# A change to a kernel

A Trainium2 kernel in Tile for eight cores. Each change is traced through the code before it is run; then its result is given, and at the end why.

## The inputs

From the reference program:

~~~python
D_MODEL = 1024
BATCH = 1
SEQ = 512
DEPTH = 1
HEAD_DIM = 64
DILATED_GROUPS = ((128, 1), (512, 4), (2048, 16))
N_DIL = len(DILATED_GROUPS)
HEADS_PER_GROUP = 8
N_ATTN_HEADS = N_DIL * HEADS_PER_GROUP
ATTN_WIDTH = N_ATTN_HEADS * HEAD_DIM
ATTN_OUT_WIDTH = HEADS_PER_GROUP * HEAD_DIM
ATTN_BLOCK = 128
N_REL_BUCKETS = 32
REL_MAX_DISTANCE = 2048
D_INNER = 2 * D_MODEL
SSM_HEAD_DIM = 64
N_SSM_HEADS = D_INNER // SSM_HEAD_DIM
N_SSM_GROUPS = 4
HEADS_PER_SSM_GROUP = N_SSM_HEADS // N_SSM_GROUPS
D_STATE = 128
CONV_WIDTH = 4
SSD_CHUNK = 128
XBC_WIDTH = D_INNER + 2 * N_SSM_GROUPS * D_STATE
N_BRANCHES = 2
D_FF = -(-8 * D_MODEL // (3 * 256)) * 256
IN_PROJ_WIDTH = 3 * ATTN_WIDTH + D_INNER + XBC_WIDTH + N_SSM_HEADS + N_BRANCHES * D_MODEL
EPS = 1e-6
kernel_name = "hybrid_dilated_attn_ssd_gated_block"
_drawn_inputs = setup_float32
def setup_float32(seed: int = 0) -> dict:
    key = jax.random.key(0)
    ks = jax.random.split(key, 20)
    f32 = jnp.float32
    nrm = lambda k, shape, scale: jax.random.normal(k, shape, f32) * scale
    dt0 = jnp.exp(jax.random.uniform(ks[5], (DEPTH, N_SSM_HEADS), f32, math.log(1e-3), math.log(1e-1)))
    return {
        "x": nrm(ks[0], (BATCH, SEQ, D_MODEL), 1.0),
        "norm1_w": 1.0 + nrm(ks[1], (DEPTH, D_MODEL), 0.02),
        "w_in": nrm(ks[2], (DEPTH, D_MODEL, IN_PROJ_WIDTH), D_MODEL ** -0.5),
        "conv_w": nrm(ks[3], (DEPTH, CONV_WIDTH, XBC_WIDTH), CONV_WIDTH ** -0.5),
        "conv_b": nrm(ks[4], (DEPTH, XBC_WIDTH), 0.02),
        "dt_bias": dt0 + jnp.log(-jnp.expm1(-dt0)),
        "a_log": jnp.log(jax.random.uniform(ks[6], (DEPTH, N_SSM_HEADS), f32, 1.0, 16.0)),
        "d_skip": 1.0 + nrm(ks[7], (DEPTH, N_SSM_HEADS), 0.1),
        "ssm_norm_w": 1.0 + nrm(ks[8], (DEPTH, D_INNER), 0.02),
        "w_attn_branch": nrm(ks[9], (DEPTH, ATTN_OUT_WIDTH, D_MODEL), ATTN_OUT_WIDTH ** -0.5),
        "w_ssm_branch": nrm(ks[10], (DEPTH, D_INNER, D_MODEL), D_INNER ** -0.5),
        "w_out": nrm(ks[11], (DEPTH, D_MODEL, D_MODEL), D_MODEL ** -0.5),
        "norm2_w": 1.0 + nrm(ks[12], (DEPTH, D_MODEL), 0.02),
        "w_ffn_in": nrm(ks[13], (DEPTH, D_MODEL, 2 * D_FF), D_MODEL ** -0.5),
        "w_ffn_out": nrm(ks[14], (DEPTH, D_FF, D_MODEL), D_FF ** -0.5),
        "rel_bias": nrm(ks[15], (N_REL_BUCKETS, N_ATTN_HEADS), 0.5),
        "final_norm_w": 1.0 + nrm(ks[16], (D_MODEL,), 0.02),
    }
def setup_float32(seed=0):
    import zlib
    import numpy as np
    out = dict(_drawn_inputs(seed))
    spreads = {}
    factors = {'norm1_w': 3.174,
     'conv_b': 3.836,
     'ssm_norm_w': 5.367,
     'norm2_w': 4.333,
     'final_norm_w': 23.35,
     'd_skip': 41.698}
    for name, (base, spread) in spreads.items():
        noise = np.random.default_rng([zlib.crc32(name.encode()), seed]).standard_normal(out[name].shape)
        drawn = base * np.exp(spread * noise) if base else spread * noise
        out[name] = __import__('jax').numpy.asarray(drawn.astype(out[name].dtype))
    for name, factor in factors.items():
        out[name] = (out[name] * factor).astype(out[name].dtype)
    return out
def setup_inputs():
    return {k: jnp.asarray(v).astype(jnp.bfloat16) for k, v in setup_float32(0).items()}
~~~

## The kernel

This version passes the check below. Lines that stand in the diff are not repeated here, as marked.

~~~python
import numpy as np
import ml_dtypes
import concourse.bass as bass
from concourse import mybir
BF = mybir.dt.bfloat16
F32 = mybir.dt.float32
ACT = mybir.ActivationFunctionType
ALU = mybir.AluOpType
AX = mybir.AxisListType
EPS = 1e-6
ALL = ("core_a", "core_b", "hbm")
NEG = -1e30
def input_shard_spec():
    return {
        "w_attn_branch": (None, None, ALL),
        "w_ssm_branch": (None, None, ALL),
        "w_out": (None, None, ALL),
        "w_ffn_out": (None, None, ALL),
    }
def _bucket(d):
    d = np.asarray(d)
    df = np.maximum(d, 1).astype(np.float32)
    large = 16 + (np.log(df / np.float32(16)) / np.float32(np.log(2048 / 16)) * np.float32(16)).astype(np.int32)
    large = np.minimum(large, 31)
    return np.where(d < 16, d, large)
EW = 640
def _consts():
    i = np.arange(128)
    ident = (i[:, None] == i[None, :])
    flip = (i[:, None] + i[None, :] == 127)
    tri = (i[:, None] <= i[None, :])
    strict = (i[:, None] > i[None, :])
    ones = np.ones((128, 128))
    c = np.concatenate([ident, flip, tri, strict, ones], axis=1).astype(np.float32)
    oh = np.zeros((33, 3, EW), np.float32)
    s = 511 - np.arange(EW)
    for g, (window, dil) in enumerate(((128, 1), (512, 4), (2048, 16))):
        ok = (s >= 0) & (s % dil == 0) & (s <= window)
        b = _bucket(np.clip(s, 0, None))
        oh[b[ok], g, np.nonzero(ok)[0]] = 1.0
        oh[32, g, ~ok] = 1.0
    return c.astype(ml_dtypes.bfloat16), oh.reshape(33, 3 * EW).astype(ml_dtypes.bfloat16)
def kernel(tc, ins, outs):
    nc = tc.nc
    G8 = [list(range(8))]
    cst_np, oh_np = _consts()
    cst_d = nc.inline_tensor(cst_np, name="kc_cst")
    oh_d = nc.inline_tensor(oh_np, name="kc_oh")
    escr = nc.dram_tensor("kc_escr", [3, EW], BF)
    pid = nc.sync.partition_id()
    grp = pid // 2
    x = ins["x"]
    w_in = ins["w_in"]
    out = outs[0]
    wk = w_in[0, :, :].rearrange("(k p) c -> p k c", p=128)
    OQ, OK_, OV, OZ, OX, ODT, OG = 0, 1536, 3072, 4608, 6656, 9728, 9760
    from contextlib import ExitStack
    es = ExitStack()
    with es:
        es.enter_context(nc.allow_non_contiguous_dma(reason="parameter columns"))
        es.enter_context(nc.allow_low_precision(reason="bf16 operands"))
        P1 = es.enter_context(tc.sbuf_pool(name="p1", bufs=1))
        PS = es.enter_context(tc.psum_pool(name="ps", bufs=1))
        esA = ExitStack()
        PA = esA.enter_context(tc.sbuf_pool(name="pa", bufs=1))
        WA = esA.enter_context(tc.sbuf_pool(name="wa2", bufs=2))
        W2 = esA.enter_context(tc.sbuf_pool(name="w2", bufs=2))
        def sa(shape, dt, name, tag=None):
            return PA.tile(shape, dt, name=name, tag=tag or name)
        def sb(shape, dt, name):
            return P1.tile(shape, dt, name=name)
        def big(name, shape=(128, 512), dt=F32):
            return PS.tile(list(shape), dt, name=name, tag="big", bufs=5)
        def sm(name, shape=(128, 512), dt=F32):
            return PS.tile(list(shape), dt, name=name, tag="sm", bufs=3)
# ... lines 76 to 82 stand in the diff
        nc.vector.memset(wrm[:], 0.0)
        for t in range(4):
# ... lines 85 to 123 stand in the diff
        nhalf = sb([128, 4], F32, "nhalf")
        nc.gpsimd.memset(nhalf[:], -0.5)
        def rsqrt(dst, src_ap, n):
            nc.gpsimd.tensor_tensor(out=dst, in0=src_ap, in1=nhalf[:, 0:n], op=ALU.pow)
        ysnd = [sb([128, 258], BF, f"ysnd{t}") for t in range(4)]
        ybuf = [sb([128, 8, 258], BF, f"ybuf{t}") for t in range(4)]
        asnd = [sb([64, 128], BF, f"asnd{t}") for t in range(4)]
        abuf = [sb([64, 8, 128], BF, f"abuf{t}") for t in range(4)]
        msnd = [sb([128, 128], BF, f"msnd{t}") for t in range(4)]
# ... lines 133 to 144 stand in the diff
        sems = list(cc.sems)
        def allgather(dst, src):
# ... lines 147 to 155 stand in the diff
        pw = big("pw")
# ... lines 157 to 163 stand in the diff
            junk = W2.tile([128, 1024], BF, name="junk", tag="ot")
            if t < 3:
                nc.scalar.activation(out=junk[:], in_=x_sb[t][:], func=ACT.Square, accum_out=ssq[:, t:t + 1])
            else:
                nc.vector.tensor_tensor_reduce(out=junk[:], in0=x_sb[t][:], in1=x_sb[t][:], scale=1.0, scalar=0.0,
# ... lines 169 to 181 stand in the diff
        rs = sb([128, 4], F32, "rs")
        ms = sb([128, 4], F32, "ms")
        nc.vector.tensor_scalar(out=ms[:], in0=ssq[:], scalar1=4.0 / 1024, scalar2=4 * EPS, op0=ALU.mult, op1=ALU.add)
# ... lines 185 to 194 stand in the diff
            wm = wxs if m < 2 else wbc
            ps = big("psp")
# ... lines 197 to 214 stand in the diff
        dgl4 = W2.tile([128, 4, 128], BF, name="dgl4", tag="sg")
        for t in range(4):
            ts_ = slice(t * 128, (t + 1) * 128)
            dgh = dgh4[:, t, :]
            nc.scalar.activation(out=dgh, in_=ident, func=ACT.Copy, scale=rs[:, t:t + 1])
            dgl = dgl4[:, t, :]
            nc.vector.scalar_tensor_tensor(out=dgl, in0=ident, scalar=rs[:, t:t + 1], in1=dgh, op0=ALU.mult, op1=ALU.subtract)
        ps1 = proj_conv(1)
        for t in range(4):
            ts_ = slice(t * 128, (t + 1) * 128)
# ... lines 225 to 244 stand in the diff
        zs = [sa([128, 256], BF, f"zs{c}") for c in range(4)]
        dtr = sb([128, 4, 4], F32, "dtr")
        for c in range(4):
            ps = big("pst")
            for k in range(8):
                nc.tensor.matmul(ps[:, 0:452], xT[:, k, c * 128:(c + 1) * 128], wt[:, k, 0:452], start=(k == 0), stop=(k == 7))
            nc.vector.scalar_tensor_tensor(out=dtr[:, c, :], in0=ps[:, 192:196], scalar=rs[:, c:c + 1], in1=hpf[:, 0, :], op0=ALU.mult, op1=ALU.add)
            zt = WA.tile([128, 256], F32, name="zt")
            nc.scalar.activation(out=zt[:], in_=ps[:, 196:452], func=ACT.Tanh, scale=hr[:, c:c + 1])
            nc.vector.scalar_tensor_tensor(out=zs[c][:], in0=zt[:], scalar=1.0, in1=ps[:, 196:452], op0=ALU.add, op1=ALU.mult)
            nc.scalar.activation(out=vt[c][:], in_=ps[:, 0:192], func=ACT.Copy, scale=rs[:, c:c + 1])
        dtf = dtr[:].rearrange("p c h -> p (c h)")
        nabs = sb([128, 16], F32, "nabs")
        nc.vector.scalar_tensor_tensor(out=nabs[:], in0=dtf, scalar=-1.0, in1=dtf, op0=ALU.mult, op1=ALU.min)
        ex = sb([128, 20], F32, "ex")
        nc.scalar.activation(out=ex[:, 16:20], in_=hpf[:, 1, :], func=ACT.Exp)
        nc.scalar.activation(out=ex[:, 0:16], in_=nabs[:], func=ACT.Exp)
        nega = ex[:, 16:20]
        lnv = sb([128, 16], F32, "lnv")
        nc.scalar.activation(out=lnv[:], in_=ex[:, 0:16], func=ACT.Ln, bias=1.0)
        dt = sb([128, 4, 4], F32, "dt")
        nc.vector.scalar_tensor_tensor(out=dt[:].rearrange("p c h -> p (c h)"), in0=dtf, scalar=0.0, in1=lnv[:], op0=ALU.max, op1=ALU.add)
        dta = sb([128, 16], BF, "dta")
        nc.vector.scalar_tensor_tensor(out=dta[:].rearrange("p (c h) -> p c h", h=4), in0=dt[:], scalar=-1.0,
                                       in1=nega.unsqueeze(1).to_broadcast([128, 4, 4]), op0=ALU.mult, op1=ALU.mult)
        dec = sb([128, 3, 4, 4], F32, "dec")
        mva = sa([128, 4, 4, 128], BF, "mva", tag="wxs")
        mv = [mva[:, c, :, :] for c in range(4)]
        for c in range(4):
            (nc.vector if c == 0 else nc.gpsimd).tensor_tensor(
                out=mv[c], in0=tri.unsqueeze(1).to_broadcast([128, 4, 128]),
                in1=dta[:, 4 * c:4 * c + 4].unsqueeze(2).to_broadcast([128, 4, 128]), op=ALU.mult)
        dD = sa([128, 2, 128], BF, "dD")
        for h in range(4):
            t_, o_ = h // 2, 64 * (h % 2)
            nc.gpsimd.tensor_scalar(out=dD[:, t_, o_:o_ + 64], in0=ident[:, o_:o_ + 64], scalar1=hpf[:, 2, h:h + 1], scalar2=None, op0=ALU.mult)
        wg = sa([128, 8, 256], BF, "wg")
        for j in range(2):
            nc.sync.dma_start(out=wg[:, :, 128 * j:128 * j + 128], in_=wk[:, :, bass.ds(pid * 128 + (OG + 1024 * j), 128)])
        nwo = sb([128, 2], BF, "nwo")
        nc.sync.dma_start(out=nwo[:], in_=ins["ssm_norm_w"][0, bass.ds(pid * 256, 256)].rearrange("(p k) -> p k", k=2))
        w2o = sb([128, 1], BF, "w2o")
        nc.sync.dma_start(out=w2o[:], in_=ins["norm2_w"][0, bass.ds(pid * 128, 128)].rearrange("(p k) -> p k", k=1))
        ws = sb([128, 16, 128], BF, "ws")
        nc.sync.dma_start(out=ws[:].rearrange("p (s k) c -> p s k c", k=2), in_=ins["w_ssm_branch"][0, :, :].rearrange("(s p k) c -> p s k c", p=128, k=2))
        wa = sb([64, 8, 128], BF, "wa")
        nc.sync.dma_start(out=wa[:], in_=ins["w_attn_branch"][0, :, :].rearrange("(s p) c -> p s c", p=64))
        wo = sb([128, 8, 128], BF, "wo")
        nc.sync.dma_start(out=wo[:], in_=ins["w_out"][0, :, :].rearrange("(s p) c -> p s c", p=128))
        xo = sb([128, 4, 128], BF, "xo")
        nc.sync.dma_start(out=xo[:], in_=x[0, :, :].rearrange("(t p) c -> p t c", p=128)[:, :, bass.ds(pid * 128, 128)])
        wf = sb([128, 8, 704], BF, "wf")
# ... lines 297 to 303 stand in the diff
        fwo = sb([128, 128], BF, "fwo")
        nc.sync.dma_start(out=fwo[:], in_=ins["final_norm_w"][bass.ds(pid * 128, 128)].unsqueeze(0).to_broadcast([128, 128]))
        nwf = sb([128, 2], F32, "nwf")
        nc.gpsimd.tensor_copy(out=nwf[:], in_=nwo[:])
        w2f = sb([128, 1], F32, "w2f")
# ... lines 309 to 315 stand in the diff
            if i == 0:
                nc.vector.scalar_tensor_tensor(out=qT[0][:], in0=ps[:], scalar=0.125, in1=rb[:], op0=ALU.mult, op1=ALU.mult)
# ... lines 318 to 335 stand in the diff
        def s1(c):
            cs = slice(c * 128, (c + 1) * 128)
            pss = big("pseg")
            nc.tensor.matmul(pss[:], strict, mv[c].rearrange("p h i -> p (h i)"), start=True, stop=True)
            L = WA.tile([128, 4, 128], BF, name="L")
            nc.scalar.activation(out=L[:].rearrange("p h i -> p (h i)"), in_=pss[:], func=ACT.Exp)
            pst = sm("ptr", (128, 384), BF)
# ... lines 343 to 362 stand in the diff
            cs = slice(c * 128, (c + 1) * 128)
            bt, xdt, xw, M = S1[c]
            st_prev = states[-1]
            if c < 3:
                psn = sm("pstate")
                nc.tensor.matmul(psn[:, 0:256], bt[:], xw[:].rearrange("p h d -> p (h d)"), start=True, stop=True)
                st = WA.tile([128, 256], BF, name="st")
                if c == 0:
                    nc.vector.tensor_copy(out=st[:], in_=psn[:, 0:256])
                else:
                    std = WA.tile([128, 4, 64], F32, name="std")
                    nc.gpsimd.tensor_tensor(out=std[:], in0=st_prev[:].rearrange("p (h d) -> p h d", h=4),
                                            in1=dec[:, 2, c, :].unsqueeze(2).to_broadcast([128, 4, 64]), op=ALU.mult)
                    nc.vector.tensor_tensor(out=st[:], in0=psn[:, 0:256], in1=std[:].rearrange("p h d -> p (h d)"), op=ALU.add)
                states.append(st)
            psy = big("py")
            nc.tensor.matmul(psy[:, 0:128], xc[0][:, cs], dD[:, 0, :], start=True, stop=False)
            nc.tensor.matmul(psy[:, 128:256], xc[1][:, cs], dD[:, 1, :], start=False, stop=False)
            for h in range(4):
                nc.tensor.matmul(psy[:, 64 * h:64 * h + 64], M[:, h, :], xdt[:, h, :], start=False, stop=(h == 3 and c == 0))
            if c > 0:
                nc.tensor.matmul(psy[:, 256:512], CT[:, cs], st_prev[:], start=False, stop=True)
            yg = WA.tile([128, 256], BF, name="yg")
            if c > 0:
                tmp = WA.tile([128, 4, 64], F32, name="ytmp")
                nc.vector.tensor_tensor(out=tmp[:], in0=psy[:, 256:512].rearrange("p (h d) -> p h d", h=4),
                                        in1=dec[:, 0, c, :].unsqueeze(2).to_broadcast([128, 4, 64]), op=ALU.mult)
                nc.vector.tensor_tensor(out=tmp[:].rearrange("p h d -> p (h d)"), in0=psy[:, 0:256], in1=tmp[:].rearrange("p h d -> p (h d)"), op=ALU.add)
# ... lines 391 to 400 stand in the diff
            psT = sm("pyt", (128, 256), BF)
# ... lines 402 to 409 stand in the diff
            lo0 = max(0, 128 * (c - 1))
            widths = [128 * (c + 1) - lo0, 128 * (c + 1), 128 * (c + 1)]
            P = P2[:, c % 2, :]
            groups = [[0, 2], [1]] if c < 2 else [[0], [1], [2]]
            ng = len(groups)
            mx = WA.tile([128, 3], F32, name="mx")
            banks = []
            for b, gs in enumerate(groups):
                ps = big("pS")
                o = 0
                for g in gs:
                    if g < 2:
                        q_, k_, pr = qT[0], kT[0], slice(64 * g, 64 * g + 64)
                    else:
                        q_, k_, pr = qT[1], kT[1], slice(0, 64)
                    lo = lo0 if g == 0 else 0
                    w = widths[g]
                    hx = lo + 128 * (3 - c)
                    nc.tensor.matmul(ps[:, o:o + w], flip, HK[g][:, hx:hx + w], start=True, stop=False)
                    nc.tensor.matmul(ps[:, o:o + w], q_[pr, cs], k_[pr, lo:lo + w], start=False, stop=True)
                    o += w
                nc.vector.tensor_reduce(out=mx[:, b:b + 1], in_=ps[:, 0:o], axis=AX.X, op=ALU.max)
                banks.append((ps, o))
            nm = WA.tile([128, 1], F32, name="nm")
            nc.vector.tensor_reduce(out=nm[:], in_=mx[:, 0:ng], axis=AX.X, op=ALU.max, negate=True)
            den = WA.tile([128, 3], F32, name="den")
            off = 0
            for b, (ps, o) in enumerate(banks):
                nc.scalar.activation(out=P[:, off:off + o], in_=ps[:, 0:o], func=ACT.Exp, bias=nm[:, 0:1], accum_out=den[:, b:b + 1])
                off += o
            blocks = []
            off = 0
            for g in [g for gs in groups for g in gs]:
                lo = lo0 if g == 0 else 0
                for b in range(widths[g] // 128):
# ... lines 445 to 456 stand in the diff
            for b0 in range(0, nb, 4):
                b1 = min(nb, b0 + 4)
                pp = sm("pPT", (128, 512), BF)
                for i in range(b0, b1):
                    nc.tensor.transpose(pp[:, (i - b0) * 128:(i - b0 + 1) * 128], P[:, blocks[i][2]:blocks[i][2] + 128], ident)
                if b0 % 8 == 4:
                    nc.vector.tensor_copy(out=PT[:, b0 * 128:b1 * 128], in_=pp[:, 0:(b1 - b0) * 128])
# ... lines 464 to 470 stand in the diff
            for i, (g, kb, _) in enumerate(blocks):
                nc.tensor.matmul(pso[:, 0:64], PT[:, i * 128:(i + 1) * 128], vt[kb][:, 64 * g:64 * g + 64], start=(i == 0), stop=(i == nb - 1))
            o_ = WA.tile([128, 64], BF, name="o_")
            nc.scalar.activation(out=o_[:], in_=pso[:, 0:64], func=ACT.Copy, scale=rden[:])
            AT[c] = o_
        def a4(c):
            pat = sm("paT", (64, 128), BF)
            nc.tensor.transpose(pat[:], AT[c][:], ident)
            nc.vector.tensor_copy(out=asnd[c][:], in_=pat[:])
            allgather(abuf[c], asnd[c])
        def gates(c):
            ps = big("psg")
            for k in range(8):
                nc.tensor.matmul(ps[:, 0:256], xT[:, k, c * 128:(c + 1) * 128], wg[:, k, :], start=(k == 0), stop=(k == 7))
            nc.scalar.activation(out=gt[c], in_=ps[:, 0:256], func=ACT.Tanh, scale=hr[:, c:c + 1])
        MS, MT_, HT_, UT_ = {}, {}, {}, {}
        h1a = sa([128, 4, 128], F32, "h1a", tag="oh")
# ... lines 488 to 494 stand in the diff
            nc.vector.tensor_scalar(out=gm2[:], in0=gm[:], scalar1=1.0 / 512, scalar2=EPS, op0=ALU.mult, op1=ALU.add)
            gr = W2.tile([128, 4], F32, name="gr")
            rsqrt(gr[:], gm2[:], 4)
            psS = big("pSS")
            for g in range(4):
# ... lines 500 to 505 stand in the diff
                nc.vector.scalar_tensor_tensor(out=S[:], in0=psS[:, g * 128:(g + 1) * 128], scalar=gr[:, g:g + 1], in1=S[:], op0=ALU.mult, op1=ALU.add)
            nc.vector.scalar_tensor_tensor(out=S[:], in0=gt[t][:, 128:256], scalar=1.0, in1=S[:], op0=ALU.add, op1=ALU.mult)
            MS[t] = S
        def mA(t):
            S = MS[t]
            psA = sm("pA")
            for s in range(8):
                nc.tensor.matmul(psA[:, 0:128], abuf[t][:, s, :], wa[:, s, :], start=(s == 0), stop=(s == 7))
            A = W2.tile([128, 128], F32, name="A")
            nc.vector.scalar_tensor_tensor(out=A[:], in0=gt[t][:, 0:128], scalar=1.0, in1=psA[:, 0:128], op0=ALU.add, op1=ALU.mult)
            mg = W2.tile([128, 128], BF, name="mg")
            nc.vector.tensor_tensor(out=mg[:], in0=A[:], in1=S[:], op=ALU.add)
            MT_[t] = mg
        def mT(t):
            pm = sm("pmT", (128, 128), BF)
            nc.tensor.transpose(pm[:], MT_[t][:], ident)
            nc.scalar.mul(out=msnd[t][:], in_=pm[:], mul=0.5)
            allgather(mbuf[t], msnd[t])
        def hH(t):
            ph = sm("pH")
            for s in range(8):
                nc.tensor.matmul(ph[:, 0:128], mbuf[t][:, s, :], wo[:, s, :], start=(s == 0), stop=(s == 7))
# ... lines 528 to 537 stand in the diff
            nc.tensor.transpose(pm[:], HT_[t][:], ident)
            nc.scalar.activation(out=hsnd[t][:, 0:128], in_=pm[:], func=ACT.Copy, scale=w2f[:])
            allgather(hbuf[t], hsnd[t])
# ... lines 541 to 547 stand in the diff
            rsqrt(r2[:], sq2[:], 1)
            r22 = W2.tile([128, 1], F32, name="r22")
            nc.vector.scalar_tensor_tensor(out=r22[:], in0=r2[:], scalar=2.0, in1=r2[:], op0=ALU.mult, op1=ALU.mult)
            pgt = big("pfg")
            pup = big("pfu")
            for s in range(8):
                nc.tensor.matmul(pgt[:, 0:352], hbt[:, s, 0:128], wf[:, s, 0:352], start=(s == 0), stop=(s == 7))
            for s in range(8):
                nc.tensor.matmul(pup[:, 0:352], hbt[:, s, 0:128], wf[:, s, 352:704], start=(s == 0), stop=(s == 7))
# ... lines 557 to 590 stand in the diff
            rsqrt(r3[:], sq2[:], 1)
# ... lines 592 to 605 stand in the diff
~~~

## The check

Each version is built for the chip and then run in the instruction-level simulator with its race detector on. The run must end, and the outputs must be finite and agree with the reference within bounds. A version can fail by a data race, a semaphore race, a deadlock, NaN or inf, wrong values, a read of memory that it has not written, or a refusal by the build. The simulator fills memory that was never written with NaN and refuses most reads of bytes that still belong to an earlier tile. Tile gives a tile its slot at its first write; tiles of one tag take their slots in the order in which the code first writes them, while other ready work may be reordered; a deadlock over slots is found when the kernel is built. The race detector takes semaphore waits and drains, with what follows from them, as order. Queue order serves between TensorE's matmuls and transposes, except in the row-tile case below; on another engine it does not order a compute instruction's write after an earlier compute instruction's read, whatever the distance. It also counts as data races, when nothing orders them, two engines on one PSUM bank and 32-partition quadrant, reads included; two matmuls from different row tiles of one tiling mode into one bank and quadrant; and two Pool instructions in which different Q7 cores both read or both write the same 16 partitions, the cores being counted from each operand's start partition. A wait on an engine's compute instruction covers its earlier compute instructions. Most reads of SBUF or PSUM bytes last written under another tensor's name are refused, padding included.

## Change 1, to the kernel above

~~~diff
--- before.py
+++ after.py
@@ -76,7 +76,8 @@
         x_sb = [sa([128, 1024], BF, f"x{t}") for t in range(4)]
         idt = sb([128, 128], BF, "idt")
         ident = idt[:]
-        w1 = sb([128, 8], BF, "w1")
+        w1r = sb([8, 128], BF, "w1r")
+        cvr = sb([20, 128], BF, "cvr")
         cst = sb([128, 512], BF, "cst")
         flip, tri, strict, ones = [cst[:, i * 128:(i + 1) * 128] for i in range(4)]
         wrm = sb([128, 512], BF, "wrm")
@@ -85,39 +86,34 @@
             nc.sync.dma_start(out=x_sb[t][:], in_=x[0, t * 128:(t + 1) * 128, :])
             if t == 0:
                 nc.scalar.dma_start(out=idt[:], in_=cst_d[:, 0:128])
-                nc.scalar.dma_start(out=w1[:], in_=ins["norm1_w"][0, :].rearrange("(k p) -> p k", p=128))
+                nc.scalar.dma_start(out=w1r[:], in_=ins["norm1_w"][0, :].rearrange("(k p) -> k p", p=128))
         nc.scalar.dma_start(out=cst[:], in_=cst_d[:, 128:640])
         wxs = sa([128, 8, 256], BF, "wxs")
         wbc = sa([128, 8, 256], BF, "wbc")
         for h in range(2):
             ks = slice(4 * h, 4 * h + 4)
             nc.sync.dma_start(out=wxs[:, ks, :], in_=wk[:, ks, bass.ds(pid * 256 + OX, 256)])
-        nc.sync.dma_start(out=wbc[:, :, 0:128], in_=wk[:, :, bass.ds(grp * 128 + (OX + 2048), 128)])
-        cw = sb([128, 4, 4], BF, "cw")
-        cb = sb([128, 4], BF, "cb")
         cwd = ins["conv_w"]
         cbd = ins["conv_b"]
         for m in range(4):
-            if m < 2:
-                off = pid * 256 + 128 * m
-            else:
-                off = grp * 128 + (2048 + 512 * (m - 2))
-            nc.sync.dma_start(out=cw[:, m, :], in_=cwd[0, :, bass.ds(off, 128)].rearrange("t p -> p t"))
-            nc.sync.dma_start(out=cb[:, m:m + 1], in_=cbd[0:1, bass.ds(off, 128)].rearrange("o p -> p o"))
-        nc.sync.dma_start(out=wbc[:, :, 128:256], in_=wk[:, :, bass.ds(grp * 128 + (OX + 2560), 128)])
+            off = pid * 256 + 128 * m if m < 2 else grp * 128 + (2048 + 512 * (m - 2))
+            nc.sync.dma_start(out=cvr[4 * m:4 * m + 4, :], in_=cwd[0, :, bass.ds(off, 128)])
+            nc.sync.dma_start(out=cvr[16 + m:17 + m, :], in_=cbd[0:1, bass.ds(off, 128)])
         oh = sa([33, 3, EW], BF, "oh")
         nc.scalar.dma_start(out=oh[:], in_=oh_d[:, :].rearrange("b (g m) -> b g m", g=3))
         relc = sb([33, 3], BF, "relc")
         nc.vector.memset(relc[:], NEG)
-        nc.sync.dma_start(out=relc[0:32, :], in_=ins["rel_bias"][:, :].rearrange("b (g h) -> b g h", g=3)[:, :, bass.ds(pid, 1)])
         wt = sa([128, 8, 456], BF, "wt")
         for g in range(3):
             nc.sync.dma_start(out=wt[:, :, 64 * g:64 * g + 64], in_=wk[:, :, bass.ds(pid * 64 + (OV + 512 * g), 64)])
         nc.sync.dma_start(out=wt[:, :, 192:196], in_=wk[:, :, bass.ds(pid * 4 + ODT, 4)])
         nc.sync.dma_start(out=wt[:, :, 196:452], in_=wk[:, :, bass.ds(pid * 256 + OZ, 256)])
+        for j in range(2):
+            nc.sync.dma_start(out=wbc[:, :, 128 * j:128 * j + 128], in_=wk[:, :, bass.ds(grp * 128 + (OX + 2048 + 512 * j), 128)])
         hp = sb([128, 3, 4], BF, "hp")
         for i, nm in enumerate(("dt_bias", "a_log", "d_skip")):
             nc.sync.dma_start(out=hp[:, i, :], in_=ins[nm][0:1, bass.ds(pid * 4, 4)].to_broadcast([128, 4]))
+        nc.sync.dma_start(out=relc[0:32, :], in_=ins["rel_bias"][:, :].rearrange("b (g h) -> b g h", g=3)[:, :, bass.ds(pid, 1)])
         wqk = sa([128, 8, 384], BF, "wqk")
         for b, base in enumerate((OQ, OQ + 512, OK_, OK_ + 512, OQ + 1024, OK_ + 1024)):
             nc.sync.dma_start(out=wqk[:, :, 64 * b:64 * b + 64], in_=wk[:, :, bass.ds(pid * 64 + base, 64)])
@@ -133,12 +129,10 @@
         mbuf = [sb([128, 8, 128], BF, f"mbuf{t}") for t in range(4)]
         hsnd = [sb([128, 130], BF, f"hsnd{t}") for t in range(4)]
         hbuf = [sb([128, 8, 130], BF, f"hbuf{t}") for t in range(4)]
-        usnd = [sb([128, 384], BF, f"usnd{t}") for t in range(4)]
-        ubuf = [sb([128, 8, 384], BF, f"ubuf{t}") for t in range(4)]
+        usnd = [sb([118, 384], BF, f"usnd{t}") for t in range(4)]
+        ubuf = [sb([118, 8, 384], BF, f"ubuf{t}") for t in range(4)]
         osnd = [sb([128, 130], BF, f"osnd{t}") for t in range(4)]
         obuf = [sb([128, 8, 130], BF, f"obuf{t}") for t in range(4)]
-        for t in range(4):
-            nc.gpsimd.memset(usnd[t][96:128, :], 0.0)
         cc = es.enter_context(tc.collective(
             replica_groups=G8, sems=24,
             shared_outs=[b[:] for b in (*ybuf, *abuf, *mbuf, *hbuf, *ubuf, *obuf)]))
@@ -147,9 +141,6 @@
             s = sems.pop(0)
             n = cc.remote_dma_broadcast_einops(dst[:], src[:], remote_sem=s, repeat="R p f -> S p R f")
             cc.wait_inc(s, n, acquire=[dst[:]])
-        def put_sum(dst, s_):
-            nc.vector.tensor_copy(out=dst[:, 0:1], in_=s_[:])
-            nc.vector.tensor_tensor(out=dst[:, 1:2], in0=s_[:], in1=dst[:, 0:1], op=ALU.subtract)
         ENG = mybir.EngineType
         man = ExitStack()
         man.enter_context(tc.manual_schedule(engines={ENG.PE}))
@@ -157,7 +148,9 @@
         for i in range(9):
             nc.tensor.matmul(pw[:], wrm[:, 0:128], wrm[:], start=True, stop=True)
         w1f = sb([128, 8], F32, "w1f")
-        nc.vector.tensor_copy(out=w1f[:], in_=w1[:])
+        pw1 = sm("pw1", (128, 8), BF)
+        nc.tensor.transpose(pw1[:], w1r[:], ident[0:8, 0:8])
+        nc.scalar.copy(out=w1f[:], in_=pw1[:])
         xT = sa([128, 8, 512], BF, "xT")
         ssq = sb([128, 4], F32, "ssq")
         def square(t):
@@ -169,13 +162,15 @@
                                                op0=ALU.mult, op1=ALU.add, accum_out=ssq[:, t:t + 1])
         for t in range(4):
             ts_ = slice(t * 128, (t + 1) * 128)
-            pt_ = big("pxT", (128, 1024), BF)
+            pt_ = big("pxT", (128, 768), BF)
+            pu_ = sm("pxU", (128, 256), BF)
             for k in range(8):
-                nc.tensor.transpose(pt_[:, k * 128:(k + 1) * 128], x_sb[t][:, k * 128:(k + 1) * 128], ident)
+                d_ = pt_[:, k * 128:(k + 1) * 128] if k < 6 else pu_[:, (k - 6) * 128:(k - 5) * 128]
+                nc.tensor.transpose(d_, x_sb[t][:, k * 128:(k + 1) * 128], ident)
             nc.vector.tensor_tensor(out=xT[:, 0:6, ts_], in0=pt_[:, 0:768].rearrange("p (k c) -> p k c", k=6),
                                     in1=w1f[:, 0:6].unsqueeze(2).to_broadcast([128, 6, 128]), op=ALU.mult)
             for k in range(6, 8):
-                nc.scalar.activation(out=xT[:, k, ts_], in_=pt_[:, k * 128:(k + 1) * 128], func=ACT.Copy, scale=w1f[:, k:k + 1])
+                nc.scalar.activation(out=xT[:, k, ts_], in_=pu_[:, (k - 6) * 128:(k - 5) * 128], func=ACT.Copy, scale=w1f[:, k:k + 1])
         for t in range(4):
             square(t)
         hr = sb([128, 4], F32, "hr")
@@ -185,10 +180,10 @@
         rsqrt(hr[:], ms[:], 4)
         nc.vector.tensor_scalar(out=rs[:], in0=hr[:], scalar1=2.0, scalar2=None, op0=ALU.mult)
         rb = sa([128, 512], F32, "rb")
-        cwf = sb([128, 4, 4], F32, "cwf")
-        nc.vector.tensor_scalar(out=cwf[:], in0=cw[:], scalar1=0.5, scalar2=None, op0=ALU.mult)
-        cbf = sb([128, 4], F32, "cbf")
-        nc.vector.tensor_scalar(out=cbf[:], in0=cb[:], scalar1=0.5, scalar2=None, op0=ALU.mult)
+        cwf = sb([128, 20], F32, "cwf")
+        pcv = sm("pcv", (128, 20), BF)
+        nc.tensor.transpose(pcv[:], cvr[:], ident[0:20, 0:20])
+        nc.scalar.mul(out=cwf[:], in_=pcv[:], mul=0.5)
         xc = [sa([128, 512], BF, f"xc{m}") for m in range(4)]
         BT, CT = xc[2], xc[3]
         def proj_conv(m):
@@ -197,18 +192,18 @@
             for k in range(8):
                 nc.tensor.matmul(ps[:], wm[:, k, (m % 2) * 128:(m % 2) * 128 + 128], xT[:, k, :], start=(k == 0), stop=(k == 7))
             return ps
-        def conv(m, ps):
+        def conv(m, ps, eng):
             xr = WA.tile([128, 516], BF, name="xr")
-            nc.vector.memset(xr[:, 0:3], 0.0)
+            nc.gpsimd.memset(xr[:, 0:3], 0.0)
             nc.vector.tensor_tensor(out=xr[:, 3:515], in0=ps[:], in1=rb[:], op=ALU.mult)
             acc = sa([128, 512], F32, f"cacc{m}", tag=f"x{m % 2}")
-            nc.scalar.activation(out=acc[:], in_=xr[:, 0:512], func=ACT.Identity, scale=cwf[:, m, 0:1], bias=cbf[:, m:m + 1])
+            nc.scalar.activation(out=acc[:], in_=xr[:, 0:512], func=ACT.Identity, scale=cwf[:, 4 * m:4 * m + 1], bias=cwf[:, 16 + m:17 + m])
             for j in range(1, 4):
-                nc.vector.scalar_tensor_tensor(out=acc[:], in0=xr[:, j:j + 512], scalar=cwf[:, m, j:j + 1], in1=acc[:],
-                                               op0=ALU.mult, op1=ALU.add)
+                eng.scalar_tensor_tensor(out=acc[:], in0=xr[:, j:j + 512], scalar=cwf[:, 4 * m + j:4 * m + j + 1], in1=acc[:],
+                                         op0=ALU.mult, op1=ALU.add)
             th = sa([128, 512], F32, f"cth{m}", tag=f"x{2 + m % 2}")
             nc.scalar.activation(out=th[:], in_=acc[:], func=ACT.Tanh)
-            nc.vector.scalar_tensor_tensor(out=xc[m][:], in0=th[:], scalar=1.0, in1=acc[:], op0=ALU.add, op1=ALU.mult)
+            eng.scalar_tensor_tensor(out=xc[m][:], in0=th[:], scalar=1.0, in1=acc[:], op0=ALU.add, op1=ALU.mult)
         ps0 = proj_conv(0)
         prb = sm("prb")
         dgh4 = W2.tile([128, 4, 128], BF, name="dgh4", tag="sg")
@@ -225,20 +220,8 @@
             nc.tensor.matmul(prb[:, ts_], ones, dgh4[:, t, :], start=True, stop=False)
             nc.tensor.matmul(prb[:, ts_], ones, dgl4[:, t, :], start=False, stop=True)
         nc.scalar.copy(out=rb[:], in_=prb[:])
-        conv(0, ps0)
-        conv(1, ps1)
-        conv(2, proj_conv(2))
-        conv(3, proj_conv(3))
-        esb = sa([1, 3, EW], BF, "esb")
-        for g in range(3):
-            for h0, hn in ((0, 512), (512, EW - 512)):
-                pe_ = sm("pe")
-                nc.tensor.matmul(pe_[0:1, 0:hn], relc[:, g:g + 1], oh[:, g, h0:h0 + hn], start=True, stop=True)
-                nc.scalar.copy(out=esb[:, g, h0:h0 + hn], in_=pe_[0:1, 0:hn])
-        nc.scalar.dma_start(out=escr[:, :].unsqueeze(0), in_=esb[:])
-        hka = sa([128, 3, 512], BF, "hka", tag="wbc")
-        HK = [hka[:, g, :] for g in range(3)]
-        nc.scalar.dma_start(out=hka[:], in_=bass.AP(escr, 0, [[1, 128], [EW, 3], [1, 512]]))
+        conv(0, ps0, nc.vector)
+        conv(1, ps1, nc.vector)
         hpf = sb([128, 3, 4], F32, "hpf")
         nc.vector.tensor_copy(out=hpf[:], in_=hp[:])
         vt = [sa([128, 192], BF, f"v{c}") for c in range(4)]
@@ -297,7 +280,8 @@
         fk = ins["w_ffn_in"][0, :, :].rearrange("(k p) c -> p k c", p=128)
         for j in range(2):
             nc.sync.dma_start(out=wf[:, :, 352 * j:352 * j + 352], in_=fk[:, :, bass.ds(pid * 352 + 2816 * j, 352)])
-        wd = sb([128, 8, 3, 128], BF, "wd")
+        wd = sb([118, 8, 3, 128], BF, "wd")
+        nc.gpsimd.memset(wd[96:118, :, 1:3, :], 0.0)
         fo = ins["w_ffn_out"][0, :, :].rearrange("(s r) c -> s r c", s=8)
         nc.sync.dma_start(out=wd[0:117, :, :, :], in_=fo[:, 0:351, :].rearrange("s (r k) c -> r s k c", k=3))
         nc.sync.dma_start(out=wd[117:118, :, 0, :], in_=fo[:, 351:352, :].rearrange("s r c -> r s c"))
@@ -309,7 +293,7 @@
         nc.gpsimd.tensor_copy(out=w2f[:], in_=w2o[:])
         qT = [sa([128, 512], BF, f"qT{i}") for i in range(2)]
         kT = [sa([128, 512], BF, f"kT{i}") for i in range(2)]
-        for i in range(3):
+        def qk(i):
             ps = big("psq")
             for k in range(8):
                 nc.tensor.matmul(ps[:], wqk[:, k, 128 * i:128 * i + 128], xT[:, k, :], start=(k == 0), stop=(k == 7))
@@ -318,18 +302,35 @@
             elif i == 1:
                 nc.vector.tensor_tensor(out=kT[0][:], in0=ps[:], in1=rb[:], op=ALU.mult)
             else:
+                nc.vector.tensor_tensor(out=kT[1][0:64, :], in0=ps[64:128, :], in1=rb[64:128, :], op=ALU.mult)
                 nc.vector.scalar_tensor_tensor(out=qT[1][0:64, :], in0=ps[0:64, :], scalar=0.125, in1=rb[0:64, :], op0=ALU.mult, op1=ALU.mult)
-                k2 = W2.tile([128, 512], BF, name="k2", tag="u")
-                nc.vector.tensor_tensor(out=k2[64:128, :], in0=ps[64:128, :], in1=rb[64:128, :], op=ALU.mult)
-                nc.scalar.copy(out=kT[1][0:64, :], in_=k2[64:128, :])
+        conv(2, proj_conv(2), nc.vector)
+        c3 = proj_conv(3)
         psd = sm("psd")
         nc.tensor.matmul(psd[:, 0:16], tri, dta[:], start=True, stop=True)
         nc.tensor.matmul(psd[:, 16:32], strict, dta[:], start=True, stop=True)
         nc.tensor.matmul(psd[:, 32:48], ones, dta[:], start=True, stop=True)
         nc.scalar.activation(out=dec[:].rearrange("p a c h -> p (a c h)"), in_=psd[:, 0:48], func=ACT.Exp)
+        conv(3, c3, nc.vector)
+        qk(0)
+        pe_ = sm("pe")
+        for g in range(3):
+            for b in range(5):
+                nc.tensor.matmul(pe_[:, 5 * g + b:5 * g + b + 1], oh[:, g, b * 128:(b + 1) * 128], relc[:, g:g + 1], start=True, stop=True)
+        ecol = sb([128, 15], BF, "ecol")
+        nc.scalar.copy(out=ecol[:], in_=pe_[:, 0:15])
+        pet = sm("pet", (15, 128), BF)
+        nc.tensor.transpose(pet[:], ecol[:], ident)
+        erow = sb([15, 128], BF, "erow")
+        nc.scalar.copy(out=erow[:], in_=pet[:])
+        nc.scalar.dma_start(out=escr[:, :].rearrange("g (b p) -> (g b) p", p=128), in_=erow[:])
+        hka = sa([128, 3, 512], BF, "hka")
+        HK = [hka[:, g, :] for g in range(3)]
+        nc.scalar.dma_start(out=hka[:], in_=bass.AP(escr, 0, [[1, 128], [EW, 3], [1, 512]]))
+        qk(1)
         P2 = sa([128, 2, 1280], BF, "P2", tag="wt")
         PT2 = sa([128, 2, 1280], BF, "PT2", tag="wqk")
-        gta = sa([128, 4, 256], F32, "gta", tag="esb")
+        gta = sa([128, 4, 256], F32, "gta", tag="wbc")
         gt = [gta[:, c, :] for c in range(4)]
         S1, AT = {}, {}
         states = [None]
@@ -343,20 +344,20 @@
             nc.tensor.transpose(pst[:, 0:128], xc[0][:, cs], ident)
             nc.tensor.transpose(pst[:, 128:256], xc[1][:, cs], ident)
             nc.tensor.transpose(pst[:, 256:384], BT[:, cs], ident)
-            bt = WA.tile([128, 128], BF, name="btok")
-            nc.scalar.copy(out=bt[:], in_=pst[:, 256:384])
-            xdt = WA.tile([128, 4, 64], BF, name="xdt")
+            xdt = WA.tile([128, 4, 64], BF, name="xdt", bufs=3)
             nc.vector.tensor_tensor(out=xdt[:], in0=pst[:, 0:256].rearrange("p (h d) -> p h d", h=4),
                                     in1=dt[:, c, :].unsqueeze(2).to_broadcast([128, 4, 64]), op=ALU.mult)
+            bt = WA.tile([128, 128], BF, name="btok", bufs=3)
+            nc.scalar.copy(out=bt[:], in_=pst[:, 256:384])
             psc = sm("pcb")
             nc.tensor.matmul(psc[:, 0:128], BT[:, cs], CT[:, cs], start=True, stop=True)
             cbm = WA.tile([128, 128], BF, name="cbm")
             nc.vector.tensor_tensor(out=cbm[:], in0=psc[:, 0:128], in1=tri, op=ALU.mult)
             xw = None
             if c < 3:
-                xw = WA.tile([128, 4, 64], BF, name="xw")
+                xw = WA.tile([128, 4, 64], BF, name="xw", bufs=3)
                 nc.gpsimd.tensor_tensor(out=xw[:], in0=xdt[:], in1=dec[:, 1, c, :].unsqueeze(2).to_broadcast([128, 4, 64]), op=ALU.mult)
-            M = WA.tile([128, 4, 128], BF, name="M")
+            M = WA.tile([128, 4, 128], BF, name="M", bufs=3)
             nc.vector.tensor_tensor(out=M[:], in0=L[:], in1=cbm[:].unsqueeze(1).to_broadcast([128, 4, 128]), op=ALU.mult)
             S1[c] = (bt, xdt, xw, M)
         def s2(c):
@@ -391,10 +392,8 @@
                 nc.vector.scalar_tensor_tensor(out=yg[:], in0=tmp[:].rearrange("p h d -> p (h d)"), scalar=hr[:, c:c + 1], in1=zs[c][:], op0=ALU.mult, op1=ALU.mult)
             else:
                 nc.vector.scalar_tensor_tensor(out=yg[:], in0=psy[:, 0:256], scalar=hr[:, c:c + 1], in1=zs[c][:], op0=ALU.mult, op1=ALU.mult)
-            yss = WA.tile([128, 1], F32, name="yss")
-            junk2 = WA.tile([128, 256], BF, name="junk2")
-            nc.scalar.activation(out=junk2[:], in_=yg[:], func=ACT.Square, accum_out=yss[:])
-            put_sum(ysnd[c][:, 256:258], yss)
+            junk2 = WA.tile([128, 256], BF, name="junk2", bufs=1)
+            nc.scalar.activation(out=junk2[:], in_=yg[:], func=ACT.Square, accum_out=ysnd[c][:, 256:257])
             S1[c] = yg
         def s3(c):
             yg = S1[c]
@@ -402,8 +401,8 @@
             yv = yg[:].rearrange("p (q k) -> p k q", k=2)
             for k in range(2):
                 nc.tensor.transpose(psT[:, k * 128:(k + 1) * 128], yv[:, k, :], ident)
-            nc.scalar.activation(out=ysnd[c][:, 0:128], in_=psT[:, 0:128], func=ACT.Copy, scale=nwf[:, 0:1])
-            nc.vector.tensor_scalar(out=ysnd[c][:, 128:256], in0=psT[:, 128:256], scalar1=nwf[:, 1:2], scalar2=None, op0=ALU.mult)
+            for k in range(2):
+                nc.scalar.activation(out=ysnd[c][:, k * 128:(k + 1) * 128], in_=psT[:, k * 128:(k + 1) * 128], func=ACT.Copy, scale=nwf[:, k:k + 1])
             allgather(ybuf[c], ysnd[c])
         def a1(c):
             cs = slice(c * 128, (c + 1) * 128)
@@ -445,12 +444,9 @@
                     blocks.append((g, lo // 128 + b, off + 128 * b))
                 off += widths[g]
             rden = WA.tile([128, 1], F32, name="rden")
-            dsum = WA.tile([128, 1], F32, name="dsum")
-            nc.vector.tensor_reduce(out=dsum[:], in_=den[:, 0:ng], axis=AX.X, op=ALU.add)
-            nc.vector.reciprocal(out=rden[:], in_=dsum[:])
-            AT[c] = (blocks, rden)
+            AT[c] = (blocks, den, ng)
         def a2(c):
-            blocks, rden = AT[c]
+            blocks = AT[c][0]
             P = P2[:, c % 2, :]
             PT = PT2[:, c % 2, :]
             nb = len(blocks)
@@ -464,7 +460,11 @@
                 else:
                     nc.scalar.copy(out=PT[:, b0 * 128:b1 * 128], in_=pp[:, 0:(b1 - b0) * 128])
         def a3(c):
-            blocks, rden = AT[c]
+            blocks, den, ng = AT[c]
+            dsum = WA.tile([128, 1], F32, name="dsum")
+            nc.vector.tensor_reduce(out=dsum[:], in_=den[:, 0:ng], axis=AX.X, op=ALU.add)
+            rden = WA.tile([128, 1], F32, name="rden")
+            nc.vector.reciprocal(out=rden[:], in_=dsum[:])
             PT = PT2[:, c % 2, :]
             nb = len(blocks)
             pso = sm("pO")
@@ -488,7 +488,7 @@
         h1 = [h1a[:, t, :] for t in range(4)]
         def mS(t):
             yb = ybuf[t]
-            ssq_ = yb[:, :, 256:258].rearrange("p (g two) o -> p g two o", two=2)
+            ssq_ = yb[:, :, 256:257].rearrange("p (g two) o -> p g two o", two=2)
             gm = W2.tile([128, 4], F32, name="gm")
             nc.vector.tensor_reduce(out=gm[:], in_=ssq_, axis=AX.XY, op=ALU.add)
             gm2 = W2.tile([128, 4], F32, name="gm2")
@@ -500,6 +500,9 @@
                 for i in range(4):
                     s, kk = 2 * g + i // 2, i % 2
                     nc.tensor.matmul(psS[:, g * 128:(g + 1) * 128], yb[:, s, kk * 128:(kk + 1) * 128], ws[:, 2 * s + kk, :], start=(i == 0), stop=(i == 3))
+            MS[t] = (gr, psS)
+        def mE(t):
+            gr, psS = MS[t]
             S = W2.tile([128, 128], F32, name="S")
             nc.vector.tensor_scalar(out=S[:], in0=psS[:, 0:128], scalar1=gr[:, 0:1], scalar2=None, op0=ALU.mult)
             for g in range(1, 4):
@@ -528,10 +531,8 @@
             hb = W2.tile([128, 128], BF, name="hb")
             nc.vector.tensor_tensor(out=hb[:], in0=ph[:, 0:128], in1=xo[:, t, :], op=ALU.add)
             nc.vector.tensor_tensor(out=h1[t], in0=ph[:, 0:128], in1=xo[:, t, :], op=ALU.add)
-            hss = W2.tile([128, 1], F32, name="hss")
-            junk3 = W2.tile([128, 128], BF, name="junk3")
-            nc.scalar.activation(out=junk3[:], in_=h1[t], func=ACT.Square, accum_out=hss[:])
-            put_sum(hsnd[t][:, 128:130], hss)
+            junk3 = W2.tile([128, 128], BF, name="junk3", bufs=1)
+            nc.scalar.activation(out=junk3[:], in_=h1[t], func=ACT.Square, accum_out=hsnd[t][:, 128:129])
             HT_[t] = hb
         def hT(t):
             pm = sm("phT", (128, 128), BF)
@@ -541,7 +542,7 @@
         def fF(t):
             hbt = hbuf[t]
             sq = W2.tile([128, 1], F32, name="sq")
-            nc.vector.tensor_reduce(out=sq[:], in_=hbt[:, :, 128:130], axis=AX.XY, op=ALU.add)
+            nc.vector.tensor_reduce(out=sq[:], in_=hbt[:, :, 128:129], axis=AX.XY, op=ALU.add)
             sq2 = W2.tile([128, 1], F32, name="sq2")
             nc.vector.tensor_scalar(out=sq2[:], in0=sq[:], scalar1=4.0 / 1024, scalar2=4 * EPS, op0=ALU.mult, op1=ALU.add)
             r2 = W2.tile([128, 1], F32, name="r2")
@@ -557,34 +558,32 @@
             sg = W2.tile([128, 352], F32, name="sg", tag="sg")
             nc.scalar.activation(out=sg[:], in_=pgt[:, 0:352], func=ACT.Tanh, scale=r2[:])
             nc.vector.scalar_tensor_tensor(out=sg[:], in0=sg[:], scalar=1.0, in1=pgt[:, 0:352], op0=ALU.add, op1=ALU.mult)
-            u = W2.tile([128, 352], BF, name="u", tag="u")
-            nc.vector.scalar_tensor_tensor(out=u[:], in0=pup[:, 0:352], scalar=r22[:], in1=sg[:], op0=ALU.mult, op1=ALU.mult)
+            u = W2.tile([128, 354], BF, name="u", tag="u")
+            nc.gpsimd.memset(u[:, 352:354], 0.0)
+            nc.vector.scalar_tensor_tensor(out=u[:, 0:352], in0=pup[:, 0:352], scalar=r22[:], in1=sg[:], op0=ALU.mult, op1=ALU.mult)
             UT_[t] = u
         def uT(t):
             u = UT_[t]
-            pu = sm("puT", (128, 384), BF)
-            for kk, n in ((0, 118), (1, 117), (2, 117)):
-                nc.tensor.transpose(pu[0:n, kk * 128:(kk + 1) * 128], u[:, kk:kk + 3 * (n - 1) + 1:3], ident)
-            nc.scalar.copy(out=usnd[t][0:118, 0:128], in_=pu[0:118, 0:128])
-            nc.vector.tensor_copy(out=usnd[t][0:117, 128:384], in_=pu[0:117, 128:384])
+            pu = sm("puT", (118, 384), BF)
+            for kk in range(3):
+                nc.tensor.transpose(pu[:, kk * 128:(kk + 1) * 128], u[:, kk::3], ident)
+            nc.vector.tensor_copy(out=usnd[t][:], in_=pu[:])
             allgather(ubuf[t], usnd[t])
         def oO(t):
             po = sm("pOut")
             for s in range(8):
-                for kk, n in ((0, 118), (1, 117), (2, 117)):
-                    nc.tensor.matmul(po[:, 0:128], ubuf[t][0:n, s, kk * 128:(kk + 1) * 128], wd[0:n, s, kk, :],
+                for kk in range(3):
+                    nc.tensor.matmul(po[:, 0:128], ubuf[t][:, s, kk * 128:(kk + 1) * 128], wd[:, s, kk, :],
                                      start=(s == 0 and kk == 0), stop=(s == 7 and kk == 2))
             o2 = W2.tile([128, 128], F32, name="o2")
             nc.vector.tensor_tensor(out=o2[:], in0=po[:, 0:128], in1=h1[t], op=ALU.add)
-            oss = W2.tile([128, 1], F32, name="oss")
-            junk4 = W2.tile([128, 128], BF, name="junk4")
-            nc.scalar.activation(out=junk4[:], in_=o2[:], func=ACT.Square, accum_out=oss[:])
+            junk4 = W2.tile([128, 128], BF, name="junk4", bufs=1)
+            nc.scalar.activation(out=junk4[:], in_=o2[:], func=ACT.Square, accum_out=osnd[t][:, 128:129])
             nc.vector.tensor_tensor(out=osnd[t][:, 0:128], in0=o2[:], in1=fwo[:], op=ALU.mult)
-            put_sum(osnd[t][:, 128:130], oss)
             allgather(obuf[t], osnd[t])
         def fin(t):
             sq = W2.tile([128, 1], F32, name="sq3")
-            nc.vector.tensor_reduce(out=sq[:], in_=obuf[t][:, :, 128:130], axis=AX.XY, op=ALU.add)
+            nc.vector.tensor_reduce(out=sq[:], in_=obuf[t][:, :, 128:129], axis=AX.XY, op=ALU.add)
             sq2 = W2.tile([128, 1], F32, name="sq4")
             nc.vector.tensor_scalar(out=sq2[:], in0=sq[:], scalar1=1.0 / 1024, scalar2=EPS, op0=ALU.mult, op1=ALU.add)
             r3 = W2.tile([128, 1], F32, name="r3")
@@ -592,14 +591,17 @@
             ot = W2.tile([128, 8, 128], BF, name="ot", tag="ot")
             nc.vector.tensor_scalar(out=ot[:], in0=obuf[t][:, :, 0:128], scalar1=r3[:], scalar2=None, op0=ALU.mult)
             nc.sync.dma_start(out=out[0, t * 128:(t + 1) * 128, :], in_=ot[:].rearrange("p s c -> p (s c)"))
-        def run(plan):
+        fns = dict(qk=qk, s1=s1, s2=s2, s3=s3, a1=a1, a2=a2, a3=a3, a4=a4, g=gates, mS=mS, mE=mE, mA=mA, mT=mT, hH=hH, hT=hT,
+                   fF=fF, uT=uT, oO=oO, fin=fin)
+        plan = """
+            s1:0 qk:2 a1:0 s1:1 s2:0 g:0 a1:1 a2:0 s1:2 s3:0 s2:1 a3:0 a2:1 a4:0 s3:1 a1:2 a3:1 s2:2 g:1 a4:1 mS:0 mE:0 s1:3
+            a2:2 s3:2 mA:0 a1:3 s2:3 a3:2 mT:0 g:2 mS:1 mE:1 a4:2 s3:3 a2:3 mA:1 hH:0 g:3 a3:3 mT:1 mS:2 mE:2 hT:0 a4:3 mA:2 hH:1
+            mS:3 mE:3 mT:2 hT:1 fF:0 mA:3 hH:2 mT:3 hT:2 fF:1 uT:0 hH:3 fF:2 hT:3 uT:1 oO:0 fF:3 uT:2 oO:1 fin:0 uT:3 oO:2 fin:1
+            oO:3 fin:2 fin:3
+        """
+        with tc.manual_schedule(engines={ENG.PE, ENG.Activation, ENG.DVE, ENG.Pool}):
             for item in plan.split():
                 f, i = item.split(":")
                 fns[f](int(i))
-        fns = dict(s1=s1, s2=s2, s3=s3, a1=a1, a2=a2, a3=a3, a4=a4, g=gates, mS=mS, mA=mA, mT=mT, hH=hH, hT=hT, fF=fF,
-                   uT=uT, oO=oO, fin=fin)
-        run("a1:0 s1:0 g:0 s2:0 a2:0 s1:1 a1:1 s3:0 a3:0 s2:1 g:1 a2:1 a4:0 s1:2 s3:1 a1:2 a3:1 s2:2 g:2 a2:2 a4:1 s1:3 s3:2 a1:3 a3:2 s2:3 "
-            "mS:0 a4:2 a2:3 mA:0 s3:3 g:3 a3:3 mS:1 mT:0 mA:1 a4:3 mS:2")
-        run("hH:0 mA:2 mT:1 mS:3 hT:0 mT:2 hH:1 mA:3 hT:1 fF:0 mT:3 hH:2 uT:0 hT:2 fF:1 hH:3 oO:0 uT:1 hT:3 fF:2 fin:0 oO:1 uT:2 fF:3 fin:1 oO:2 uT:3 fin:2 oO:3 fin:3")
         man.close()
         esA.close()
~~~

### Trace

1. Hunks in order.
   - Lines 76 to 123: `w1` becomes `w1r` [8,128], `cw`/`cb` become `cvr` [20,128]. The `wbc` and `relc` loads move later.
   - Lines 133 to 144: `usnd`/`ubuf` shrink to 118 partitions and the `usnd` memset goes.
   - Lines 147 to 155: `put_sum` goes.
   - Lines 157 to 181: `pw1` transpose added; `pxT` splits into `pxT` (big) and `pxU` (sm).
   - Lines 185 to 244: `cwf` [128,20] from `pcv`; `conv` takes an engine; the `esb` block leaves.
   - Lines 297 to 335: `wd` is [118,...] with a memset; `qk(i)`; `ecol`, `erow`, own tag for `hka`; `gta` takes tag `wbc`.
   - s1 to a3: bufs=3 on four tags; the sums of squares go straight into `ysnd[c][:, 256:257]`; `dsum`/`rden` move to a3.
   - mS to fin: mS splits off mE; sums go into `hsnd[t][:, 128:129]` and `osnd[t][:, 128:129]`; `u` is 354 wide.
   - End: one plan under `tc.manual_schedule` on four engines.

2. Parameter columns. `cvr[4*m:4*m+4, :]` holds taps of m and `cvr[16+m]` the bias; the transpose gives columns 4m+j and 16+m. For m=3, j=3 this is column 15, and the bias is column 19. `conv` reads `cwf[:, 4 * m + j...]` and `cwf[:, 16 + m...]`, and the 0.5 is kept by `mul=0.5`. All 20 rows are written by DMA. `w1r` row k becomes column k of `w1f`. These agree.

3. PSUM split at `pxT`. k=0..5 go to `pt_`, read by VectorE; k=6,7 go to columns 0:256 of `pu_`, read by ScalarE. Two live tiles never share a bank, so the two readers cannot collide. Closed by `d_ = ... if k < 6 else pu_[...]`.

4. Bias table. `pe_[:, 5g+b]` takes `oh` [33,128] against `relc` [33,1], one complete matmul per column, g=2, b=4 landing in column 14. As the Trainium skill's PSUM page states, a start clears bits and not data, so earlier columns keep their values. `ecol` [128,15] transposes to [15,128]; `escr` viewed as (g b) rows has 3*5=15 rows of 128. The `hka` read tops out at 127+1280+511=1918, inside 1920. All of `erow` is written. `hka` no longer takes the `wbc` slot, and `gta` (4096 B) takes the `wbc` slot (4096 B) after proj_conv(2) and (3) have read it. Closed.

5. `qk(2)`: `kT[1][0:64]` from `ps[64:128]` and `rb[64:128]`, one PSUM and one SBUF input, both starting at 64. It is legal, and rows 64:128 of `kT[1]` are never read because g=2 uses `slice(0, 64)`.

6. Space, with 32 B padding:
   - P1 114816 B
   - pa 63360 B
   - wa2 20864 B
   - w2 13632 B
   - Sum 212672 B. The Trainium skill's SBUF page gives about 208 KiB usable; about 160 B remain. The version before sums to 212480 B, so growth is 192 B. It fits on this count.

7. Does program order on four engines deadlock over slots?
   - `den` (2 bufs) now lives from a1 to a3: a1:0, a1:1, then a3:0 before a1:2, and a3:1 before a1:3.
   - `xdt`, `btok`, `xw`, `M`: s2:0 precedes s1:3.
   - `yg`: s3:0 precedes s2:2, s3:1 precedes s2:3.
   - `o_`: a4:0 precedes a3:2, a4:1 precedes a3:3.
   - `S`: mA:0 precedes mE:2, mA:1 precedes mE:3. `hb`: hT:0 precedes hH:2, hT:1 precedes hH:3.
   - `u`: uT:0 precedes fF:2, uT:1 precedes fF:3.
   - P2 half 0: a2:0 precedes a1:2; PT2 half 0: a3:0 precedes a2:2.
   - The `rden` tile made in a1 is never written, so it takes no slot. No cycle appears.

8. `mA` still reads `S = MS[t]`; mE ends with `MS[t] = S` and precedes mA for each t (mE:3 before mA:3). The tuple is not what mA sees.

9. The 118-row FFN path. `u[:, kk::3]` over 354 columns has 118 entries for each kk; kk=1 ends at 352 and kk=2 at 353, both zeroed by `nc.gpsimd.memset(u[:, 352:354], 0.0)`. `pu` [118,384] is fully written and `usnd[t][:]` takes all of it. In `wd`, row 117 at kk 1 and 2 is zeroed by the memset on 96:118, and the DMAs overwrite 0:117 and row 117 at kk 0. All 118 rows of each operand have a writer. How the broadcast counts 118 partitions is inside a builder call that returns `n`; the Trainium skill does not say.

10. Removal of `put_sum`. Its two lines wrote `dst[:, 0:1]` and `dst[:, 1:2]`, so `ysnd` columns 256 and 257, `hsnd` 128 and 129, `osnd` 128 and 129. Who writes the second column now? In `ysnd[c]`, still `sb([128, 258], BF, ...)`:
    - s2 writes 256 by `accum_out=ysnd[c][:, 256:257]`.
    - s3 for k=0 writes 0:128, for k=1 writes 128:256.
    - Column 257 has no writer. No memset of `ysnd` stands between its creation and s3, and the diff adds none.

11. Is that column read? s3:0 ends with `allgather(ybuf[c], ysnd[c])`, which runs `remote_dma_broadcast_einops(dst[:], src[:], ...)`. `src[:]` is all 258 columns on 128 partitions, so 2 bytes per partition are read unwritten. P1 has bufs=1 and one tag per name, so nothing else supplies those bytes under that name. The case repeats in `hsnd[t]` (130 wide; hT writes 0:128, hH writes 128) and `osnd[t]` (oO writes 0:128 and 128).

12. Does the column's lack of use save it? mS now reads `yb[:, :, 256:257]`, fF `128:129`, fin `128:129`; so the padding reaches no arithmetic and no output, and values would come out right. The send itself still reads it. Before the change, `usnd[t][96:128, :]` was zeroed even though oO used only 118 or 117 rows, so there the sent padding did have a writer. The finding stands on the unwritten source bytes alone.

13. Precision of the single bf16 sum: relative error about 2^-9 per core's partial, halved by the root. It is small beside bf16 operands, and `allow_low_precision` is entered.

14. Weighing. The unwritten column is met on every schedule and on every core, first at the broadcast of `ysnd[0]` in s3:0. A NaN label is the alternative, since the fill is NaN, but the act is a DMA read of memory never written. Lesser doubts are the about 160 B of space and the 118-partition broadcast. The forecast is a refused read at the first allgather.

Verdict before the run: it reads memory that it has not written, or goes out of bounds (chance of passing: 10 in 100).

### Result

The version read memory that it had not written, or went out of bounds.

~~~text
concourse.bass_interp.WorkerFailure: Worker process crashed during simulation: 3 (exit code 1), 4 (exit code 1), 6 (exit code 1)
Worker 3 raised RuntimeError: Attempt to read data for sbuf tensor ysnd0_166 (id: 23) accessed memory that's partially uninitialized
(The other workers' errors are in this exception's `raised`, and on stderr.)
~~~

## Trying a fix

Steps 10 and 11 found this fault: worker 3's `ysnd0_166` is `ysnd[0]`, whose column 257 the broadcast reads unwritten. `hsnd` and `osnd` lack column 129 likewise. A repair can write those padding columns before sending; zeroing them once keeps `put_sum` gone and the widths unchanged.

~~~diff
--- before.py
+++ after.py
@@ -134,4 +134,8 @@
         osnd = [sb([128, 130], BF, f"osnd{t}") for t in range(4)]
         obuf = [sb([128, 8, 130], BF, f"obuf{t}") for t in range(4)]
+        for t in range(4):
+            nc.gpsimd.memset(ysnd[t][:, 257:258], 0.0)
+            nc.gpsimd.memset(hsnd[t][:, 129:130], 0.0)
+            nc.gpsimd.memset(osnd[t][:, 129:130], 0.0)
         cc = es.enter_context(tc.collective(
             replica_groups=G8, sems=24,
~~~

Each of the twelve send buffers gets its last column from a memset at partition 0, disjoint from all later writes, and no space is added. Every broadcast source is then fully written, and the padding still reaches no arithmetic. Two risks remain from parts the first run may not have reached: the 118-partition broadcast of `usnd`, and the single bf16 sums. The four-engine plan has already passed the build, so success is likely. Chance of passing: 80 in 100.

The patched version passed the check.

The check passes with columns 257 and 129 written, so the fault is cured: each broadcast source now has a writer for all its bytes. The patched version was not run on a chip. All of the change is kept, at the price of twelve small Pool memsets; the sends still carry an unused column. The `hsnd` and `osnd` memsets were not tested alone. Writing the columns was not the only possible repair: send and receive buffers without the spare column would have nothing unwritten to send. That was not tried. No further place shows in the printed lines.

## Why change 1 failed

The rule that decides is the check's own: most reads of memory that the version has not written are refused, this send's read of its source among them, whether or not the value is used. A `repeat=` broadcast is a push, so each sender reads its own source, and `src[:]` takes the padding with the data. Before the change `put_sum` protected these lines by writing a remainder beside each rounded sum.

By the code only the checker objects: the stray columns enter no arithmetic or output, so the memsets change no output either.

The trace in hindsight. The forecast was right, and steps 10 and 11 decided it. The space sum in step 6 recounts to 212672 B, about 160 B under the limit, with growth of 192 B. The patched version, which adds only memsets, passes the check as a whole. That settles for this check the open doubts: the space, the 118-partition broadcast that step 9 left to the builder, the slot order of step 7, and the single bf16 sum that step 13 judged small by estimate. Step 12 rightly kept the padding out of the outputs.

To carry over. When a change narrows what is written into a buffer that is still sent whole, find the writer of every byte of the send's source, over all its columns and partitions, including padding that no receiver uses.
